# A change to a kernel

A Trainium2 kernel in raw Bass. Each change is traced through the code before it is run; then its result is given, and at the end why.

## The inputs

From the reference program:

~~~python
D_MODEL = 1024
BATCH = 1
SEQ = 2048
DEPTH = 2
DEC_BATCH = 1
DEC_SEQ = 32
PAST_LEN = 1024
CHUNK = 64
N_HEADS = 16
HEAD_DIM = 64
N_KV_HEADS = 4
GQA_GROUP = N_HEADS // N_KV_HEADS
ATTN_WIDTH = N_HEADS * HEAD_DIM
KV_WIDTH = N_KV_HEADS * HEAD_DIM
WINDOW = 128
WINDOW_CHUNKS = WINDOW // CHUNK
POOL_WIDTH = D_MODEL
POOL_WINDOWS = (2, 4, 8, 16)
N_POOL_GROUPS = len(POOL_WINDOWS)
POOL_GROUP_WIDTH = POOL_WIDTH // N_POOL_GROUPS
POOL_HIST = max(POOL_WINDOWS) - 1
N_POOL_LAYERS = (DEPTH + 1) // 2
N_ATTN_LAYERS = DEPTH // 2
NORM_EPS = 1e-6
MASK_VALUE = -1e30
kernel_name = "chunk_streaming_pool_swa_hybrid_step"
_drawn_inputs = setup_inputs
def setup_inputs(seed: int = 0) -> dict:
    key = jax.random.key(seed)
    ks = jax.random.split(key, 18)
    nrm = jax.random.normal
    f32 = jnp.float32
    return {
        "x_prompt": nrm(ks[0], (BATCH, SEQ, D_MODEL), f32),
        "x_sample": nrm(ks[1], (DEC_BATCH, DEC_SEQ, D_MODEL), f32),
        "c_prompt": nrm(ks[2], (BATCH, D_MODEL), f32),
        "c_sample": nrm(ks[3], (DEC_BATCH, D_MODEL), f32),
        "cache_pool": nrm(ks[4], (N_POOL_LAYERS, DEC_BATCH, POOL_HIST, POOL_WIDTH), f32),
        "cache_k": nrm(ks[5], (N_ATTN_LAYERS, DEC_BATCH, min(WINDOW, PAST_LEN), N_KV_HEADS, HEAD_DIM), f32),
        "cache_v": nrm(ks[6], (N_ATTN_LAYERS, DEC_BATCH, min(WINDOW, PAST_LEN), N_KV_HEADS, HEAD_DIM), f32),
        "norm_g": 1.0 + 0.1 * nrm(ks[7], (DEPTH, D_MODEL), f32),
        "ada_w": 0.5 * D_MODEL ** -0.5 * nrm(ks[8], (DEPTH, D_MODEL, 3 * D_MODEL), f32),
        "ada_b": 0.02 * nrm(ks[9], (DEPTH, 3 * D_MODEL), f32),
        "pool_w_in": D_MODEL ** -0.5 * nrm(ks[10], (N_POOL_LAYERS, D_MODEL, 2 * POOL_WIDTH), f32),
        "pool_w_grp": POOL_GROUP_WIDTH ** -0.5 * nrm(ks[11], (N_POOL_LAYERS, N_POOL_GROUPS, POOL_GROUP_WIDTH, POOL_GROUP_WIDTH), f32),
        "pool_scale": 1.0 + 0.1 * nrm(ks[12], (N_POOL_LAYERS, POOL_WIDTH), f32),
        "pool_w_out": POOL_WIDTH ** -0.5 * nrm(ks[13], (N_POOL_LAYERS, POOL_WIDTH, D_MODEL), f32),
        "attn_w_in": D_MODEL ** -0.5 * nrm(ks[14], (N_ATTN_LAYERS, D_MODEL, 2 * ATTN_WIDTH + 2 * KV_WIDTH), f32),
        "attn_sinks": nrm(ks[15], (N_ATTN_LAYERS, N_HEADS), f32),
        "attn_w_out": ATTN_WIDTH ** -0.5 * nrm(ks[16], (N_ATTN_LAYERS, ATTN_WIDTH, D_MODEL), f32),
        "final_g": 1.0 + 0.1 * nrm(ks[17], (D_MODEL,), f32),
    }
def setup_inputs(seed=0):
    import zlib
    import numpy as np
    out = dict(_drawn_inputs(seed))
    spreads = {}
    factors = {'cache_pool': 2.731, 'pool_scale': 3.215, 'attn_sinks': 8.0}
    for name, (base, spread) in spreads.items():
        noise = np.random.default_rng([zlib.crc32(name.encode()), seed]).standard_normal(out[name].shape)
        drawn = base * np.exp(spread * noise) if base else spread * noise
        out[name] = __import__('jax').numpy.asarray(drawn.astype(out[name].dtype))
    for name, factor in factors.items():
        out[name] = (out[name] * factor).astype(out[name].dtype)
    return out
~~~

## The kernel

This version passes the check below. Parts that the changes do not touch are left out, as marked.

~~~python
from contextlib import ExitStack
import concourse.bass as bass
from concourse import mybir
F32 = mybir.dt.float32
F32R = mybir.dt.float32r
I32 = mybir.dt.int32
ALU = mybir.AluOpType
ACT = mybir.ActivationFunctionType
AX_X = mybir.AxisListType.X
P = 128
D_MODEL = 1024
KT = D_MODEL // P
SEQ = 2048
PART = 512
PARTS = SEQ // PART
SAMPLE = 32
COLS = PART + SAMPLE
TILES = PART // P
GROUPS = 4
WINDOWS = (2, 4, 8, 16)
HIST = 16
HEADS = 16
HEAD_DIM = 64
WINDOW = 128
EPS = 1e-6
BIG = 1e33
RING = 4
AHEAD = 2
LOWEST = -3e38
U_PROMPT = 2 * HIST
U_SAMPLE = U_PROMPT + PART + 2 * HIST
U_COLS = U_SAMPLE + SAMPLE
S_COLS = HIST + PART + HIST + SAMPLE
K_CACHE = WINDOW + PART
K_NEW = K_CACHE + WINDOW
K_COLS = K_NEW + SAMPLE
R_ADA_B, R_NORM, R_FINAL, R_POOL, R_C, R_ALL = 0, 48, 64, 72, 80, 96
def slope(h):
    return 2.0 ** (-8.0 * (h + 1) / HEADS)
def spans(c0, w):
    out = []
    if c0 < PART:
        out.append((c0, min(w, PART - c0), 0))
    if c0 + w > PART:
        s = max(c0, PART)
        out.append((s, c0 + w - s, 1))
    return out
class Schedule:
    def __init__(self):
        self.tiles, self.units, self.items, self.steps = [], [], [], []
        self.last_unit = {}
        for l in range(2):
            for n in range(3 * KT):
                self.tiles.append(("ada", l, n))
        for j in range(AHEAD):
            self.steps.append(("W", j))
        for l in range(2):
            for n in range(3 * KT):
                j = 3 * KT * l + n
                self.steps.append(("W", j + AHEAD))
                self.steps.append(("ADA", j))
            self.steps.append(("MOD", l))
        for p in range(PARTS):
            self.part(p)
        self.steps = [s for s in self.steps if s[0] != "W" or s[1] < len(self.tiles)]
        seen = {}
        for u in self.units:
            for kind in (u["kind"], "proj" if u["kind"] in ("u", "gate", "kv", "q", "agate") else None,
                         "anygate" if u["kind"] in ("gate", "agate") else None):
                if kind:
                    u["nth_" + kind] = seen.get(kind, 0) + 1
                    seen[kind] = seen.get(kind, 0) + 1
    def unit_group(self, p, tile, kind, **more):
        s = self.steps
        j = len(self.tiles)
        self.tiles.append(tile)
        s.append(("W", j + AHEAD))
        made = []
        for b, (c0, w) in enumerate(self.blocks(p)):
            made.append(self.unit(p, j, kind, b, c0, w, **more))
        self.last_unit[j] = made[-1]
        return made
    def unit(self, p, j, kind, b, c0, w, **more):
        self.units.append(dict(u=len(self.units), p=p, j=j, kind=kind, b=b, c0=c0, w=w, **more))
        return len(self.units) - 1
    def blocks(self, p):
        return [(0, COLS // 2), (COLS // 2, COLS // 2)] if p == 0 else [(0, PART)]
    def part(self, p):
        s = self.steps
        n_tok = TILES + (p == 0)
        if p == 0:
            for t in range(2):
                s.append(("XL", p, t))
        for t in range(n_tok):
            s.append(("XT", p, t))
            if t + 2 < n_tok:
                s.append(("XL", p, t + 2))
        for k in range(KT):
            s.append(("HS", p, k))
        if p + 1 < PARTS:
# ... lines 101 to 120 left out
        for g in range(GROUPS):
# ... lines 122 to 136 left out
            j = len(self.tiles)
            self.tiles.append(("grp", g))
            s.append(("W", j + AHEAD))
            for m in range(2):
                for b, (c0, w) in enumerate(self.blocks(p)):
                    u = self.unit(p, j, "z", b, c0, w, n=2 * g + m, g=g, m=m)
                    s.append(("U", u))
                    s.extend(late)
                    late = [("E1", u)]
                    self.last_unit[j] = u
            s.extend(late)
        if p in (0, PARTS - 1):
            s.append(("PS", p))
        late = []
        for n in range(KT):
            for u in self.unit_group(p, ("pout", n), "out", n=n, layer=0):
                s.append(("U", u))
                s.append(("E1", u))
                s.extend(late)
                late = [("E2", u)]
        s.extend(late)
        norm[0], layer = 0, 1
        kinds = [(0, 1), (2, 3)] + ([(4,)] if p == 0 else [])
        queue = []
        def item(g, hp, tiles):
            a = len(self.items)
            self.items.append(dict(a=a, p=p, g=g, hp=hp, tiles=tiles, sample=tiles == (4,)))
            return a
        def tick(a):
            if a is not None:
                if self.items[a]["tiles"][0] in (0,):
# ... lines 168 to 216 left out
def trunk_kernel(nc, I, O):
    sched = Schedule()
    tiles, units, items, steps = sched.tiles, sched.units, sched.items, sched.steps
    with ExitStack() as ctx:
        def sb(name, shape, dt=F32):
            return ctx.enter_context(nc.sbuf_tensor(name, shape, dt))
        def ps(name, shape):
            return ctx.enter_context(nc.psum_tensor(name, shape, F32))
        def sem(name):
            return ctx.enter_context(nc.semaphore(name))
# ... lines 227 to 229 left out
        w_hi, w_lo = sb("w_hi", [P, RING, KT * P], F32R), sb("w_lo", [P, RING, KT * P], F32R)
        w_raw = sb("w_raw", [P, 2, KT * P])
        x_in = sb("x_in", [P, 2, D_MODEL])
        work = sb("work", [P, 2, 4 * 256])
        pt_hi, pt_lo = sb("pt_hi", [P, 1024], F32R), sb("pt_lo", [P, 1024], F32R)
        q_st = sb("q_st", [P, 4, COLS], F32R)
        kv_t = sb("kv_t", [P, WINDOW + COLS])
# ... lines 237 to 242 left out
        bias = sb("bias", [P, 4, 2 * WINDOW])
        dist = sb("dist", [P, 2 * WINDOW])
# ... lines 245 to 248 left out
        nat = sb("nat", [P, P])
        ident, ones = sb("ident", [P, P]), sb("ones", [P, P])
        prm_rows, prm = sb("prm_rows", [P, P]), sb("prm", [P, R_ALL])
        hist_rows = x_in[0:HIST - 1, 0, :]
        c_t, c_s = sb("c_t", [P, 16]), sb("c_s", [P, 16])
        c_st = sb("c_st", [P, KT, 4], F32R)
        mod = sb("mod", [P, 2, 3 * KT, 2])
        gain = sb("gain", [P, 2, KT, 2])
        shift_st = sb("shift_st", [P, 2, KT, 4], F32R)
# ... lines 258 to 267 left out
        flat = work[:, :, :].rearrange("p a b -> p (a b)")
        u_rows = [flat[:, i * U_COLS:(i + 1) * U_COLS] for i in range(2)]
        win = flat[:, 2 * U_COLS:2 * U_COLS + S_COLS]
        diag = flat[:, 0:5 * P].rearrange("p (t c) -> p t c", t=5)
        og = acc[:, 0:256]
        h_half = sq[0:HEAD_DIM, 0:PART]
        ps_u = [ps(f"ps_u{i}", [P, 512]) for i in range(3)]
        ps_s, ps_t, ps_o = ps("ps_s", [P, 2, 512]), ps("ps_t", [P, 2, 512]), ps("ps_o", [P, 512])
        s_flat = ps_s[:, :, :].rearrange("p a b -> p (a b)")
        t_flat = ps_t[:, :, :].rearrange("p a b -> p (a b)")
        const_loaded = sem("const_loaded")
        pool_const, dve_const = sem("pool_const"), sem("dve_const")
        raw_loaded = [sem("raw_loaded0"), sem("raw_loaded1")]
        w_hi_ready, w_lo_ready, ada_done = sem("w_hi_ready"), sem("w_lo_ready"), sem("ada_done")
        prm_turned, prm_ready, c_tanh, c_ready, mod_ready = (
            sem("prm_turned"), sem("prm_ready"), sem("c_tanh"), sem("c_ready"), sem("mod_ready"))
        x_loaded = [sem("x_loaded0"), sem("x_loaded1")]
# ... lines 285 to 307 left out
        y_stored = [sem("y_stored0"), sem("y_stored1")]
        dve_chain, act_chain = sem("dve_chain"), sem("act_chain")
        def tile_used(eng, j):
            if j < 6 * KT:
                eng.wait_ge(ada_done, j + 1)
            else:
                eng.wait_ge(unit_done, sched.last_unit[j] + 1)
        loads, per_slot = [], [0, 0]
        for j, t in enumerate(tiles):
            per_slot[j % 2] += 32 if t[0] == "kv" else 16
            loads.append(per_slot[j % 2])
        width = [2 * 2 * P if t[0] == "grp" else KT * P for t in tiles]
        xt = [s for s in steps if s[0] == "XT"]
        xt_at = {s[1:]: n for n, s in enumerate(xt)}
# ... lines 322 to 331 left out
        def nat_free(eng, key):
            before = sum(nat_size[k] for k in nat_order[:nat_order.index(key)])
            if before:
                eng.wait_ge(nat_stored, before)
        def norms(p, r):
            return 3 * p + r + 1
        def cols(p):
            return COLS if p == 0 else PART
        def tok_span(t):
            return (COLS - P, P - SAMPLE) if t == TILES else (t * P, 0)
        def item_blocks(it):
            out = []
            for n, t in enumerate(it["tiles"]):
                for e in range(2):
                    out.append((2 * n + e, t, e, WINDOW if (it["p"] == 0 and t == 0) else 0))
            return out
        def span_of(it):
            if it["sample"]:
                return 0, 4 * SAMPLE
            return (256 if (it["p"] == 0 and it["tiles"][0] == 0) else 0), 1024
        block = ctx.enter_context(nc.Block())
        @block.sync
        def _(sp):
            def load_tile(j):
                t = tiles[j]
                dst = w_raw[:, j % 2, :].rearrange("p (k n) -> p k n", k=KT)
                if j >= 2:
                    sp.wait_ge(w_hi_ready, j - 1)
                    sp.wait_ge(w_lo_ready, j - 1)
                s = raw_loaded[j % 2]
                if t[0] == "ada":
                    sp.dma_start(dst, I["ada_w"][t[1]].rearrange("(k p) n -> p k n", p=P)[:, :, t[2] * P:(t[2] + 1) * P]).then_inc(s, 16)
                elif t[0] == "pin":
                    sp.dma_start(dst, I["pool_w_in"][0].rearrange("(k p) n -> p k n", p=P)[:, :, t[1] * P:(t[1] + 1) * P]).then_inc(s, 16)
                elif t[0] == "grp":
                    sp.dma_start(w_raw[:, j % 2, 0:4 * P].rearrange("p (k n) -> p k n", k=2),
                                 I["pool_w_grp"][0, t[1]].rearrange("(k p) n -> p k n", p=P)).then_inc(s, 16)
                elif t[0] == "pout":
                    sp.dma_start(dst, I["pool_w_out"][0].rearrange("(k p) n -> p k n", p=P)[:, :, t[1] * P:(t[1] + 1) * P]).then_inc(s, 16)
                elif t[0] == "aout":
                    sp.dma_start(dst, I["attn_w_out"][0].rearrange("(k p) n -> p k n", p=P)[:, :, t[1] * P:(t[1] + 1) * P]).then_inc(s, 16)
                elif t[0] == "ain":
                    sp.dma_start(dst, I["attn_w_in"][0].rearrange("(k p) n -> p k n", p=P)[:, :, t[1]:t[1] + P]).then_inc(s, 16)
                else:
                    src = I["attn_w_in"][0].rearrange("(k p) n -> p k n", p=P)
                    for half, at in enumerate((1024, 1280)):
                        sp.dma_start(dst[:, :, half * 64:half * 64 + 64],
                                     src[:, :, at + 64 * t[1]:at + 64 * t[1] + 64]).then_inc(s, 16)
            for name, at in (("ada_b", R_ADA_B), ("norm_g", R_NORM), ("final_g", R_FINAL), ("pool_scale", R_POOL),
                             ("c_prompt", R_C), ("c_sample", R_C + KT)):
                a = I[name] if name != "final_g" else I[name].rearrange("(o n) -> o n", o=1)
                rows = a.rearrange("l (k p) -> (l k) p", p=P)
                sp.dma_start(prm_rows[at:at + rows.shape[0], :], rows).then_inc(const_loaded, 16)
            load_tile(0)
            load_tile(1)
            sp.dma_start(hist_rows, I["cache_pool"][0, 0]).then_inc(const_loaded, 16)
            sp.dma_start(sinks[:, :], I["attn_sinks"].to_broadcast([P, HEADS])).then_inc(const_loaded, 16)
            sp.dma_start(kv_cache[:, :, 0:64], I["cache_k"][0, 0]).then_inc(const_loaded, 16)
            sp.dma_start(kv_cache[:, :, 64:128], I["cache_v"][0, 0]).then_inc(const_loaded, 16)
            sp.dma_start(O[6][0, 0, 0:WINDOW - SAMPLE], I["cache_k"][0, 0, SAMPLE:WINDOW]).then_inc(cache_copied, 16)
            sp.dma_start(O[7][0, 0, 0:WINDOW - SAMPLE], I["cache_v"][0, 0, SAMPLE:WINDOW]).then_inc(cache_copied, 16)
            for st in steps:
                if st[0] == "W" and st[1] + 2 < len(tiles):
                    load_tile(st[1] + 2)
                elif st[0] == "XL":
                    _, p, t = st
                    n = xt_at[(p, t)]
                    if n == 0:
                        sp.wait_ge(prm_ready, 2)
                    if n >= 2:
                        sp.wait_ge(x_squared, n - 1)
                    if t == TILES:
                        sp.dma_start(x_in[P - SAMPLE:P, n % 2, :], I["x_sample"][0]).then_inc(x_loaded[n % 2], 16)
                    else:
                        r0 = p * PART + t * P
                        sp.dma_start(x_in[:, n % 2, :], I["x_prompt"][0, r0:r0 + P, :]).then_inc(x_loaded[n % 2], 16)
            sp.wait_ge(cache_copied, 32)
        @block.tensor
        def _(pe):
            free = {"s": [], "t": [], "o": []}
            def claim(bank, *readers):
                for s, v in free[bank]:
                    pe.wait_ge(s, v)
                free[bank] = list(readers)
            def split_product(out, pairs):
                n = 3 * len(pairs)
                i = 0
                for whi, wlo, xhi, xlo in pairs:
                    for w, x in ((whi, xhi), (whi, xlo), (wlo, xhi)):
                        last = nc.tensor.matmul(out, w, x, start=(i == 0), stop=(i == n - 1))
                        i += 1
                return last
# ... lines 424 to 432 left out
            pe.wait_ge(dve_const, 1)
            pe.wait_ge(c_ready, 1)
            for st in steps:
                kind = st[0]
                if kind == "ADA":
                    j = st[1]
                    l, n = tiles[j][1:]
                    if n == 0:
                        claim("os"[l], (mod_ready, l + 1))
                    out = (ps_o[:, 4 * n:4 * n + 4], s_flat[:, 4 * n:4 * n + 4])[l]
                    pe.wait_ge(w_hi_ready, j + 1)
                    pe.wait_ge(w_lo_ready, j + 1)
                    for k in range(KT):
                        for h, w in enumerate((w_hi, w_lo)):
                            last = nc.tensor.matmul(out, w[:, j % RING, k * P:(k + 1) * P], c_st[:, k, :],
                                                    start=(k == 0 and h == 0), stop=(k == KT - 1 and h == 1))
                    last.then_inc(ada_done, 1)
                elif kind == "XT":
                    _, p, t = st
# ... lines 452 to 480 left out
                elif kind == "U":
                    u = units[st[1]]
                    p, j, c0, w = u["p"], u["j"], u["c0"], u["w"]
                    if u["u"] >= 3:
                        v = units[u["u"] - 3]
                        if v["kind"] in ("u", "kv"):
                            pe.wait_ge(biased, v["nth_proj"])
# ... lines 488 to 492 left out
                            pe.wait_ge(y_ready, v["nth_z"])
                        else:
                            pe.wait_ge(x_new, v["nth_out"])
                    pe.wait_ge(w_hi_ready, j + 1)
                    pe.wait_ge(w_lo_ready, j + 1)
                    bank = ps_u[u["u"] % 3]
                    slot = j % RING
                    if u["kind"] == "z":
# ... lines 501 to 506 left out
                    else:
# ... lines 508 to 524 left out
                             xh[:, k, c0:c0 + w], xl[:, k, c0:c0 + w]) for k in range(KT)])
                        if p == 0 and u["b"] == 0 and u["kind"] != "out":
                            l = 0 if u["kind"] in ("u", "gate") else 1
                            pe.wait_ge(mod_ready, l + 1)
                            for k in range(KT):
                                for h, ww in enumerate((w_hi, w_lo)):
                                    last = nc.tensor.matmul(bank[:, 504:508], ww[:, slot, k * P:(k + 1) * P],
                                                            shift_st[:, l, k, :], start=(k == 0 and h == 0),
                                                            stop=(k == KT - 1 and h == 1))
                    last.then_inc(unit_done, 1)
                elif kind == "PS":
                    p = st[1]
                    claim("o", (state_nat, 1 if p == 0 else 2))
# ... lines 538 to 609 left out
                        for n, t in enumerate(it["tiles"]):
# ... lines 611 to 633 left out
        def _(dve):
            n_chain = [0]
            def link(ins):
                n_chain[0] += 1
                ins.then_inc(dve_chain, 1)
                dve.wait_ge(dve_chain, n_chain[0])
            V = nc.vector
# ... lines 641 to 650 left out
            link(last)
            link(V.reciprocal(inv_n[:, :, :], inv_n[:, :, :]))
            dve.wait_ge(pool_const, 3)
            link(V.tensor_copy(dist[:, :], flat[:, 0:2 * WINDOW].bitcast(I32)))
            link(V.scalar_tensor_tensor(out=dist[:, :], in0=dist[:, :], scalar=-1.0, in1=dist[:, :], op0=ALU.mult, op1=ALU.max))
            V.memset(dist[0:64, 192:256], BIG)
            V.memset(dist[64:128, 0:64], BIG).then_inc(dve_const, 1)
            dve.wait_ge(const_loaded, 10 * 16)
            link(V.tensor_scalar(neg_sink[:, :], sinks[:, :], -1.0, None, ALU.mult))
            dve.wait_ge(c_tanh, 1)
            link(V.scalar_tensor_tensor(out=c_s[:, :], in0=c_t[:, :], scalar=1.0, in1=prm[:, R_C:R_C + 16], op0=ALU.add, op1=ALU.mult))
            link(V.tensor_scalar(c_s[:, :], c_s[:, :], 0.5, None, ALU.mult))
            cs = c_s[:, :].rearrange("p (v k) -> p k v", v=2)
            link(V.tensor_copy(c_st[:, :, 0:2], cs))
            V.tensor_tensor(c_st[:, :, 2:4], cs, c_st[:, :, 0:2].bitcast(F32), ALU.subtract).then_inc(c_ready, 1)
            link(V.tensor_scalar(half_ps[:, :], prm[:, R_POOL:R_POOL + KT], 0.5, None, ALU.mult))
            dve.wait_ge(prm_turned, 2)
            V.tensor_copy(u_cache[:, :, 1:HIST], s_flat[:, 0:KT * HIST].rearrange("p (k c) -> p k c", k=KT)[:, :, 0:HIST - 1]).then_inc(prm_ready, 1)
            for st in steps:
                kind = st[0]
                if kind == "MOD":
                    l = st[1]
                    dve.wait_ge(ada_done, 24 * (l + 1))
                    src = (ps_o[:, 0:96], s_flat[:, 0:96])[l].rearrange("p (n h v) -> p n v h", h=2, v=2)
                    link(V.tensor_reduce(mod[:, l], src, AX_X, ALU.add))
                    link(V.tensor_tensor(mod[:, l], mod[:, l],
                                         prm[:, R_ADA_B + 24 * l:R_ADA_B + 24 * (l + 1)].unsqueeze(2).to_broadcast([P, 24, 2]), ALU.add))
                    V.scalar_tensor_tensor(out=gain[:, l], in0=mod[:, l, KT:2 * KT, :], scalar=1.0,
                                           in1=prm[:, R_NORM + KT * l:R_NORM + KT * (l + 1)].unsqueeze(2).to_broadcast([P, KT, 2]),
                                           op0=ALU.add, op1=ALU.mult)
                    link(V.tensor_copy(shift_st[:, l, :, 0:2], mod[:, l, 0:KT, :]))
                    V.tensor_tensor(shift_st[:, l, :, 2:4], mod[:, l, 0:KT, :], shift_st[:, l, :, 0:2].bitcast(F32),
                                    ALU.subtract).then_inc(mod_ready, 1)
                    dve.wait_ge(mod_ready, l + 1)
                elif kind == "XT":
                    _, p, t = st
                    if t % 2 == 1:
# ... lines 688 to 724 left out
                elif kind == "E1":
                    u = units[st[1]]
                    p, c0, w, k = u["p"], u["c0"], u["w"], u["kind"]
                    bank = ps_u[u["u"] % 3]
                    dve.wait_ge(unit_done, u["u"] + 1)
                    if k in ("u", "gate", "kv", "q", "agate"):
                        if p == 0 and u["b"] == 0:
                            V.tensor_reduce(wb[:, u["n"], :], bank[:, 504:508].rearrange("p (h v) -> p v h", h=2), AX_X, ALU.add)
                        dve.wait_ge(rb_ready, 2 * p + (1 if k in ("u", "gate") else 2))
                        V.tensor_tensor(bank[:, 0:w], bank[:, 0:w], rstd_b[:, c0:c0 + w], ALU.mult).then_inc(scaled, 1)
                    elif k == "z":
                        i = u["m"]
# ... lines 737 to 868 left out
                    nb = 2 * len(it["tiles"])
# ... lines 870 to 912 left out
                    nt = len(it["tiles"])
# ... lines 914 to 935 left out
        def _(act):
            A = nc.scalar.activation
# ... lines 938 to 941 left out
            for st in steps:
                kind = st[0]
                if kind == "W":
                    j = st[1]
                    act.wait_ge(raw_loaded[j % 2], loads[j])
                    if j >= RING:
                        tile_used(act, j - RING)
                    A(w_hi[:, j % RING, 0:width[j]], w_raw[:, j % 2, 0:width[j]], ACT.Copy).then_inc(w_hi_ready, 1)
                elif kind == "XT":
                    _, p, t = st
# ... lines 952 to 964 left out
                elif kind == "HS":
                    _, p, k = st
                    if k == 0:
                        act.wait_ge(x_put_dve, xt_dve[(p, TILES - 1)])
                        act.wait_ge(x_put_act, xt_act[(p, TILES if p == 0 else TILES - 2)])
                        act.wait_ge(mod_ready, 1)
                    for c, w, v in spans(0, cols(p)):
                        last = A(h_hi[:, k, c:c + w], x_res[:, k, c:c + w], ACT.Copy, scale=gain[:, 0, k, v:v + 1])
                    last.then_inc(h_hi_ready, 1)
# ... lines 974 to 982 left out
                elif kind == "E1":
# ... lines 984 to 1037 left out
                    else:
                        l, n = u["layer"], u["n"]
                        if u["b"] == len(sched.blocks(p)) - 1:
# ... lines 1041 to 1046 left out
                            else:
                                act.wait_ge(yo_lo, sum(1 for x in items if x["p"] <= p))
                                act.wait_ge(og_ready, sum(1 for x in items if x["p"] <= p))
                            A(sq[:, 0:cols(p)], x_res[:, n, 0:cols(p)], ACT.Square).then_inc(sq_ready, 1)
                            if l == 0:
                                for c, ww, v in spans(0, cols(p)):
                                    last = A(h_hi[:, n, c:c + ww], x_res[:, n, c:c + ww], ACT.Copy, scale=gain[:, 1, n, v:v + 1])
                                last.then_inc(h_hi_ready, 1)
                            else:
# ... lines 1056 to 1105 left out
                    nb = 2 * len(it["tiles"])
# ... lines 1107 to 1132 left out
                    nt = len(it["tiles"])
# ... lines 1134 to 1144 left out
        def _(pool):
            G = nc.gpsimd
            G.memset(ident[:, :], 0.0).then_inc(pool_const, 1)
            pool.wait_ge(pool_const, 1)
            G.affine_select(out=ident[:, :], in_=ident[:, :], compare_op=ALU.not_equal, fill=1.0, base=0,
                            pattern=[[-1, P]], channel_multiplier=1).then_inc(pool_const, 1)
            G.iota(flat[:, 0:2 * WINDOW].bitcast(I32), pattern=[[1, 2 * WINDOW]], base=-WINDOW, channel_multiplier=-1).then_inc(pool_const, 1)
            pool.wait_ge(dve_const, 2)
            split = 0
            for st in steps:
                kind = st[0]
                if kind == "W":
                    j = st[1]
                    split = j + 1
                    pool.wait_ge(w_hi_ready, j + 1)
                    pool.wait_ge(raw_loaded[j % 2], loads[j])
                    G.tensor_tensor(w_lo[:, j % RING, 0:width[j]], w_raw[:, j % 2, 0:width[j]],
                                    w_hi[:, j % RING, 0:width[j]].bitcast(F32), ALU.subtract).then_inc(w_lo_ready, 1)
                elif kind == "NA":
                    _, p, r = st
                    nt = TILES + (p == 0)
# ... lines 1166 to 1196 left out
                elif kind == "SM":
# ... lines 1198 to 1200 left out
                    pool.wait_ge(sink_ready, a + 1)
                    r = slice(P - SAMPLE, P) if it["sample"] else slice(0, P)
                    if it["sample"]:
                        pool.wait_ge(w_lo_ready, split)
                        pool.wait_ge(norm_ready, a)
                        pool.wait_ge(bias_ready, 8 * it["p"] + 2 * it["g"] + it["hp"] + 1)
                    for n, t in enumerate(it["tiles"]):
# ... lines 1208 to 1245 left out
_INS = ['x_prompt', 'x_sample', 'c_prompt', 'c_sample', 'cache_pool', 'cache_k', 'cache_v', 'norm_g', 'ada_w', 'ada_b',
        'pool_w_in', 'pool_w_grp', 'pool_scale', 'pool_w_out', 'attn_w_in', 'attn_sinks', 'attn_w_out', 'final_g']
_KV = (1, 1, WINDOW, 4, HEAD_DIM)
_OUTS = [(1, SEQ, D_MODEL), (1, SAMPLE, D_MODEL), (1, 1, HIST - 1, D_MODEL), _KV, _KV, (1, 1, HIST - 1, D_MODEL), _KV, _KV]
def kernel(**inputs):
# ... lines 1251 to 1255 left out
    for name in _INS:
        a = _np.ascontiguousarray(inputs[name])
        arrays[f"in_{name}_dram"] = a
        ins[name] = nc.dram_tensor(f"in_{name}_dram", a.shape, mybir.dt.from_np(a.dtype), kind="ExternalInput").ap()
    outs = [nc.dram_tensor(f"out_{i}_dram", shape, F32, kind="ExternalOutput").ap() for i, shape in enumerate(_OUTS)]
# ... lines 1261 to 1264 left out
~~~

## The check

Each version is built for the chip and then run in the instruction-level simulator with its race detector on. The run must end, and the outputs must be finite and agree with the reference within bounds. A version can fail by a data race, a semaphore race, a deadlock, NaN or inf, wrong values, a read of memory that it has not written, or a refusal by the build. The simulator fills memory that was never written with NaN and refuses most reads of bytes that still belong to an earlier tile. The race detector takes semaphore waits and drains, with what follows from them, as order. Queue order serves between TensorE's matmuls and transposes, except in the row-tile case below; on another engine it does not order a compute instruction's write after an earlier compute instruction's read, whatever the distance. It also counts as data races, when nothing orders them, two engines on one PSUM bank and 32-partition quadrant, reads included; two matmuls from different row tiles of one tiling mode into one bank and quadrant; and two Pool instructions in which different Q7 cores both read or both write the same 16 partitions, the cores being counted from each operand's start partition. A wait on an engine's compute instruction covers its earlier compute instructions. Most reads of SBUF or PSUM bytes last written under another tensor's name are refused, padding included.

## Change 1, to the kernel above

~~~diff
--- before.py
+++ after.py
@@ -26,6 +26,8 @@
 BIG = 1e33
 RING = 4
 AHEAD = 2
+LANDING = 4
+RIDE = 508
 LOWEST = -3e38
 U_PROMPT = 2 * HIST
 U_SAMPLE = U_PROMPT + PART + 2 * HIST
@@ -49,17 +51,14 @@
     def __init__(self):
         self.tiles, self.units, self.items, self.steps = [], [], [], []
         self.last_unit = {}
-        for l in range(2):
-            for n in range(3 * KT):
-                self.tiles.append(("ada", l, n))
-        for j in range(AHEAD):
-            self.steps.append(("W", j))
-        for l in range(2):
-            for n in range(3 * KT):
-                j = 3 * KT * l + n
-                self.steps.append(("W", j + AHEAD))
-                self.steps.append(("ADA", j))
-            self.steps.append(("MOD", l))
+        self.riders = []
+        for l, what in ((0, 2), (1, 1), (1, 0), (1, 2)):
+            self.riders += [("ada", l, KT * what + n) for n in range(KT)]
+        self.mods = [(0, 1), (0, 0), (0, 2), (1, 1), (1, 0), (1, 2)]
+        self.direct = 2 * KT
+        for what in (1, 0):
+            for n in range(KT):
+                self.tiles.append(("ada", 0, KT * what + n))
         for p in range(PARTS):
             self.part(p)
         self.steps = [s for s in self.steps if s[0] != "W" or s[1] < len(self.tiles)]
@@ -76,10 +75,23 @@
         self.tiles.append(tile)
         s.append(("W", j + AHEAD))
         made = []
+        ride = self.ride(p, kind)
         for b, (c0, w) in enumerate(self.blocks(p)):
             made.append(self.unit(p, j, kind, b, c0, w, **more))
         self.last_unit[j] = made[-1]
+        self.carry(made[-1], ride)
         return made
+    def ride(self, p, kind):
+        if p or not self.riders or kind not in ("u", "gate", "z", "out"):
+            return None
+        r = len(self.tiles)
+        self.tiles.append(self.riders.pop(0))
+        self.steps.append(("W", r + AHEAD))
+        return r
+    def carry(self, u, ride):
+        if ride is not None:
+            self.units[u]["ride"] = ride
+            self.last_unit[ride] = u
     def unit(self, p, j, kind, b, c0, w, **more):
         self.units.append(dict(u=len(self.units), p=p, j=j, kind=kind, b=b, c0=c0, w=w, **more))
         return len(self.units) - 1
@@ -91,10 +103,23 @@
         if p == 0:
             for t in range(2):
                 s.append(("XL", p, t))
-        for t in range(n_tok):
-            s.append(("XT", p, t))
-            if t + 2 < n_tok:
-                s.append(("XL", p, t + 2))
+            for j in range(self.direct):
+                s.append(("ADA", j))
+                if j % 2 == 0 and j // 2 - 1 in range(n_tok):
+                    t = j // 2 - 1
+                    s.append(("XT", p, t))
+                    if t + 2 < n_tok:
+                        s.append(("XL", p, t + 2))
+                if j == KT - 1:
+                    s.append(("MOD", 0, 1))
+            for j in range(AHEAD):
+                s.append(("W", self.direct + j))
+            s.append(("MOD", 0, 0))
+        else:
+            for t in range(n_tok):
+                s.append(("XT", p, t))
+                if t + 2 < n_tok:
+                    s.append(("XL", p, t + 2))
         for k in range(KT):
             s.append(("HS", p, k))
         if p + 1 < PARTS:
@@ -137,16 +162,24 @@
             j = len(self.tiles)
             self.tiles.append(("grp", g))
             s.append(("W", j + AHEAD))
+            rides = [self.ride(p, "z") for m in range(2)]
+            after = [s.pop()] if rides[1] is not None else []
             for m in range(2):
                 for b, (c0, w) in enumerate(self.blocks(p)):
                     u = self.unit(p, j, "z", b, c0, w, n=2 * g + m, g=g, m=m)
+                    if b:
+                        self.carry(u, rides[m])
                     s.append(("U", u))
                     s.extend(late)
                     late = [("E1", u)]
                     self.last_unit[j] = u
+            s.extend(after)
             s.extend(late)
         if p in (0, PARTS - 1):
             s.append(("PS", p))
+        if p == 0:
+            for m in self.mods[2:5]:
+                s.append(("MOD",) + m)
         late = []
         for n in range(KT):
             for u in self.unit_group(p, ("pout", n), "out", n=n, layer=0):
@@ -155,6 +188,8 @@
                 s.extend(late)
                 late = [("E2", u)]
         s.extend(late)
+        if p == 0:
+            s.append(("MOD", 1, 2))
         norm[0], layer = 0, 1
         kinds = [(0, 1), (2, 3)] + ([(4,)] if p == 0 else [])
         queue = []
@@ -249,7 +284,6 @@
         nat = sb("nat", [P, P])
         ident, ones = sb("ident", [P, P]), sb("ones", [P, P])
         prm_rows, prm = sb("prm_rows", [P, P]), sb("prm", [P, R_ALL])
-        hist_rows = x_in[0:HIST - 1, 0, :]
         c_t, c_s = sb("c_t", [P, 16]), sb("c_s", [P, 16])
         c_st = sb("c_st", [P, KT, 4], F32R)
         mod = sb("mod", [P, 2, 3 * KT, 2])
@@ -270,15 +304,21 @@
         win = flat[:, 2 * U_COLS:2 * U_COLS + S_COLS]
         diag = flat[:, 0:5 * P].rearrange("p (t c) -> p t c", t=5)
         og = acc[:, 0:256]
+        c_pairs = c_s[:, :].rearrange("p (v k) -> p k v", v=2)
+        hist_rows = bias[0:HIST - 1, :, :].rearrange("p a b -> p (a b)")
+        offsets = kv_t[:, 0:2 * WINDOW]
+        landing = [w_raw[:, 0, :], w_raw[:, 1, :], work[:, 0, :], work[:, 1, :]]
         h_half = sq[0:HEAD_DIM, 0:PART]
         ps_u = [ps(f"ps_u{i}", [P, 512]) for i in range(3)]
         ps_s, ps_t, ps_o = ps("ps_s", [P, 2, 512]), ps("ps_t", [P, 2, 512]), ps("ps_o", [P, 512])
+        mod_bank = {1: ps_u[0], 0: ps_o}
         s_flat = ps_s[:, :, :].rearrange("p a b -> p (a b)")
         t_flat = ps_t[:, :, :].rearrange("p a b -> p (a b)")
         const_loaded = sem("const_loaded")
         pool_const, dve_const = sem("pool_const"), sem("dve_const")
         raw_loaded = [sem("raw_loaded0"), sem("raw_loaded1")]
-        w_hi_ready, w_lo_ready, ada_done = sem("w_hi_ready"), sem("w_lo_ready"), sem("ada_done")
+        work_loaded = [sem("work_loaded0"), sem("work_loaded1")]
+        w_hi_ready, w_lo_pool, w_lo_dve, ada_done = sem("w_hi_ready"), sem("w_lo_pool"), sem("w_lo_dve"), sem("ada_done")
         prm_turned, prm_ready, c_tanh, c_ready, mod_ready = (
             sem("prm_turned"), sem("prm_ready"), sem("c_tanh"), sem("c_ready"), sem("mod_ready"))
         x_loaded = [sem("x_loaded0"), sem("x_loaded1")]
@@ -308,14 +348,21 @@
         y_stored = [sem("y_stored0"), sem("y_stored1")]
         dve_chain, act_chain = sem("dve_chain"), sem("act_chain")
         def tile_used(eng, j):
-            if j < 6 * KT:
-                eng.wait_ge(ada_done, j + 1)
-            else:
+            if j >= direct:
                 eng.wait_ge(unit_done, sched.last_unit[j] + 1)
-        loads, per_slot = [], [0, 0]
+        direct = sched.direct
+        mod_at = {m: i + 1 for i, m in enumerate(sched.mods)}
+        lo_on_dve = [t[0] == "ada" for t in tiles]
+        def hi_split(eng, j):
+            eng.wait_ge(w_hi_ready, j + 1 - direct)
+        def lo_split(eng, j):
+            n = sum(1 for i in range(direct, j + 1) if lo_on_dve[i] == lo_on_dve[j])
+            eng.wait_ge(w_lo_dve if lo_on_dve[j] else w_lo_pool, n)
+        loads, per_slot = [], {}
         for j, t in enumerate(tiles):
-            per_slot[j % 2] += 32 if t[0] == "kv" else 16
-            loads.append(per_slot[j % 2])
+            slot = j % LANDING if j < direct else j % 2
+            per_slot[slot] = per_slot.get(slot, 0) + (32 if t[0] == "kv" else 16)
+            loads.append(per_slot[slot])
         width = [2 * 2 * P if t[0] == "grp" else KT * P for t in tiles]
         xt = [s for s in steps if s[0] == "XT"]
         xt_at = {s[1:]: n for n, s in enumerate(xt)}
@@ -354,11 +401,14 @@
         def _(sp):
             def load_tile(j):
                 t = tiles[j]
-                dst = w_raw[:, j % 2, :].rearrange("p (k n) -> p k n", k=KT)
-                if j >= 2:
-                    sp.wait_ge(w_hi_ready, j - 1)
-                    sp.wait_ge(w_lo_ready, j - 1)
-                s = raw_loaded[j % 2]
+                slot = j % LANDING if j < direct else j % 2
+                dst = landing[slot].rearrange("p (k n) -> p k n", k=KT)
+                if j >= direct + 2:
+                    hi_split(sp, j - 2)
+                    lo_split(sp, j - 2)
+                elif j >= LANDING:
+                    sp.wait_ge(ada_done, j - LANDING + 1)
+                s = (raw_loaded + work_loaded)[slot]
                 if t[0] == "ada":
                     sp.dma_start(dst, I["ada_w"][t[1]].rearrange("(k p) n -> p k n", p=P)[:, :, t[2] * P:(t[2] + 1) * P]).then_inc(s, 16)
                 elif t[0] == "pin":
@@ -382,8 +432,8 @@
                 a = I[name] if name != "final_g" else I[name].rearrange("(o n) -> o n", o=1)
                 rows = a.rearrange("l (k p) -> (l k) p", p=P)
                 sp.dma_start(prm_rows[at:at + rows.shape[0], :], rows).then_inc(const_loaded, 16)
-            load_tile(0)
-            load_tile(1)
+            for j in range(LANDING):
+                load_tile(j)
             sp.dma_start(hist_rows, I["cache_pool"][0, 0]).then_inc(const_loaded, 16)
             sp.dma_start(sinks[:, :], I["attn_sinks"].to_broadcast([P, HEADS])).then_inc(const_loaded, 16)
             sp.dma_start(kv_cache[:, :, 0:64], I["cache_k"][0, 0]).then_inc(const_loaded, 16)
@@ -391,13 +441,13 @@
             sp.dma_start(O[6][0, 0, 0:WINDOW - SAMPLE], I["cache_k"][0, 0, SAMPLE:WINDOW]).then_inc(cache_copied, 16)
             sp.dma_start(O[7][0, 0, 0:WINDOW - SAMPLE], I["cache_v"][0, 0, SAMPLE:WINDOW]).then_inc(cache_copied, 16)
             for st in steps:
-                if st[0] == "W" and st[1] + 2 < len(tiles):
+                if st[0] == "ADA" and st[1] + LANDING < direct + 2:
+                    load_tile(st[1] + LANDING)
+                elif st[0] == "W" and st[1] + 2 < len(tiles):
                     load_tile(st[1] + 2)
                 elif st[0] == "XL":
                     _, p, t = st
                     n = xt_at[(p, t)]
-                    if n == 0:
-                        sp.wait_ge(prm_ready, 2)
                     if n >= 2:
                         sp.wait_ge(x_squared, n - 1)
                     if t == TILES:
@@ -436,16 +486,14 @@
                 kind = st[0]
                 if kind == "ADA":
                     j = st[1]
-                    l, n = tiles[j][1:]
-                    if n == 0:
-                        claim("os"[l], (mod_ready, l + 1))
-                    out = (ps_o[:, 4 * n:4 * n + 4], s_flat[:, 4 * n:4 * n + 4])[l]
-                    pe.wait_ge(w_hi_ready, j + 1)
-                    pe.wait_ge(w_lo_ready, j + 1)
+                    n = tiles[j][2]
+                    if j == 0:
+                        claim("o", (mod_ready, 2))
+                    slot = j % LANDING
+                    pe.wait_ge((raw_loaded + work_loaded)[slot], loads[j])
                     for k in range(KT):
-                        for h, w in enumerate((w_hi, w_lo)):
-                            last = nc.tensor.matmul(out, w[:, j % RING, k * P:(k + 1) * P], c_st[:, k, :],
-                                                    start=(k == 0 and h == 0), stop=(k == KT - 1 and h == 1))
+                        last = nc.tensor.matmul(mod_bank[n // KT][:, 2 * n:2 * n + 2], landing[slot][:, k * P:(k + 1) * P], c_pairs[:, k, :],
+                                                start=(k == 0), stop=(k == KT - 1))
                     last.then_inc(ada_done, 1)
                 elif kind == "XT":
                     _, p, t = st
@@ -481,6 +529,8 @@
                 elif kind == "U":
                     u = units[st[1]]
                     p, j, c0, w = u["p"], u["j"], u["c0"], u["w"]
+                    if u["u"] == 0:
+                        pe.wait_ge(mod_ready, mod_at[(0, 1)])
                     if u["u"] >= 3:
                         v = units[u["u"] - 3]
                         if v["kind"] in ("u", "kv"):
@@ -493,8 +543,8 @@
                             pe.wait_ge(y_ready, v["nth_z"])
                         else:
                             pe.wait_ge(x_new, v["nth_out"])
-                    pe.wait_ge(w_hi_ready, j + 1)
-                    pe.wait_ge(w_lo_ready, j + 1)
+                    hi_split(pe, j)
+                    lo_split(pe, j)
                     bank = ps_u[u["u"] % 3]
                     slot = j % RING
                     if u["kind"] == "z":
@@ -525,12 +575,20 @@
                              xh[:, k, c0:c0 + w], xl[:, k, c0:c0 + w]) for k in range(KT)])
                         if p == 0 and u["b"] == 0 and u["kind"] != "out":
                             l = 0 if u["kind"] in ("u", "gate") else 1
-                            pe.wait_ge(mod_ready, l + 1)
+                            pe.wait_ge(mod_ready, mod_at[(l, 0)])
                             for k in range(KT):
                                 for h, ww in enumerate((w_hi, w_lo)):
                                     last = nc.tensor.matmul(bank[:, 504:508], ww[:, slot, k * P:(k + 1) * P],
                                                             shift_st[:, l, k, :], start=(k == 0 and h == 0),
                                                             stop=(k == KT - 1 and h == 1))
+                    if "ride" in u:
+                        r = u["ride"]
+                        hi_split(pe, r)
+                        lo_split(pe, r)
+                        for k in range(KT):
+                            for h, ww in enumerate((w_hi, w_lo)):
+                                last = nc.tensor.matmul(bank[:, RIDE:RIDE + 4], ww[:, r % RING, k * P:(k + 1) * P],
+                                                        c_st[:, k, :], start=(k == 0 and h == 0), stop=(k == KT - 1 and h == 1))
                     last.then_inc(unit_done, 1)
                 elif kind == "PS":
                     p = st[1]
@@ -651,7 +709,7 @@
             link(last)
             link(V.reciprocal(inv_n[:, :, :], inv_n[:, :, :]))
             dve.wait_ge(pool_const, 3)
-            link(V.tensor_copy(dist[:, :], flat[:, 0:2 * WINDOW].bitcast(I32)))
+            link(V.tensor_copy(dist[:, :], offsets.bitcast(I32)))
             link(V.scalar_tensor_tensor(out=dist[:, :], in0=dist[:, :], scalar=-1.0, in1=dist[:, :], op0=ALU.mult, op1=ALU.max))
             V.memset(dist[0:64, 192:256], BIG)
             V.memset(dist[64:128, 0:64], BIG).then_inc(dve_const, 1)
@@ -660,28 +718,44 @@
             dve.wait_ge(c_tanh, 1)
             link(V.scalar_tensor_tensor(out=c_s[:, :], in0=c_t[:, :], scalar=1.0, in1=prm[:, R_C:R_C + 16], op0=ALU.add, op1=ALU.mult))
             link(V.tensor_scalar(c_s[:, :], c_s[:, :], 0.5, None, ALU.mult))
-            cs = c_s[:, :].rearrange("p (v k) -> p k v", v=2)
-            link(V.tensor_copy(c_st[:, :, 0:2], cs))
-            V.tensor_tensor(c_st[:, :, 2:4], cs, c_st[:, :, 0:2].bitcast(F32), ALU.subtract).then_inc(c_ready, 1)
+            link(V.tensor_copy(c_st[:, :, 0:2], c_pairs))
+            V.tensor_tensor(c_st[:, :, 2:4], c_pairs, c_st[:, :, 0:2].bitcast(F32), ALU.subtract).then_inc(c_ready, 1)
             link(V.tensor_scalar(half_ps[:, :], prm[:, R_POOL:R_POOL + KT], 0.5, None, ALU.mult))
             dve.wait_ge(prm_turned, 2)
             V.tensor_copy(u_cache[:, :, 1:HIST], s_flat[:, 0:KT * HIST].rearrange("p (k c) -> p k c", k=KT)[:, :, 0:HIST - 1]).then_inc(prm_ready, 1)
             for st in steps:
                 kind = st[0]
                 if kind == "MOD":
-                    l = st[1]
-                    dve.wait_ge(ada_done, 24 * (l + 1))
-                    src = (ps_o[:, 0:96], s_flat[:, 0:96])[l].rearrange("p (n h v) -> p n v h", h=2, v=2)
-                    link(V.tensor_reduce(mod[:, l], src, AX_X, ALU.add))
-                    link(V.tensor_tensor(mod[:, l], mod[:, l],
-                                         prm[:, R_ADA_B + 24 * l:R_ADA_B + 24 * (l + 1)].unsqueeze(2).to_broadcast([P, 24, 2]), ALU.add))
-                    V.scalar_tensor_tensor(out=gain[:, l], in0=mod[:, l, KT:2 * KT, :], scalar=1.0,
-                                           in1=prm[:, R_NORM + KT * l:R_NORM + KT * (l + 1)].unsqueeze(2).to_broadcast([P, KT, 2]),
-                                           op0=ALU.add, op1=ALU.mult)
-                    link(V.tensor_copy(shift_st[:, l, :, 0:2], mod[:, l, 0:KT, :]))
-                    V.tensor_tensor(shift_st[:, l, :, 2:4], mod[:, l, 0:KT, :], shift_st[:, l, :, 0:2].bitcast(F32),
-                                    ALU.subtract).then_inc(mod_ready, 1)
-                    dve.wait_ge(mod_ready, l + 1)
+                    _, l, what = st
+                    ns = slice(KT * what, KT * (what + 1))
+                    if (l, what) in sched.mods[:2]:
+                        dve.wait_ge(ada_done, KT * mod_at[(l, what)])
+                        src = mod_bank[what][:, 2 * KT * what:2 * KT * (what + 1)].rearrange("p (n v) -> p n v", v=2)
+                    else:
+                        src = mod[:, l, ns, :]
+                    add = V.tensor_tensor(mod[:, l, ns, :], src,
+                                          prm[:, R_ADA_B + 24 * l + KT * what:R_ADA_B + 24 * l + KT * (what + 1)]
+                                          .unsqueeze(2).to_broadcast([P, KT, 2]), ALU.add)
+                    if what == 0:
+                        link(add)
+                        link(V.tensor_copy(shift_st[:, l, :, 0:2], mod[:, l, ns, :]))
+                        V.tensor_tensor(shift_st[:, l, :, 2:4], mod[:, l, ns, :], shift_st[:, l, :, 0:2].bitcast(F32),
+                                        ALU.subtract).then_inc(mod_ready, 1)
+                    elif what == 1:
+                        link(add)
+                        V.scalar_tensor_tensor(out=gain[:, l], in0=mod[:, l, ns, :], scalar=1.0,
+                                               in1=prm[:, R_NORM + KT * l:R_NORM + KT * (l + 1)].unsqueeze(2).to_broadcast([P, KT, 2]),
+                                               op0=ALU.add, op1=ALU.mult).then_inc(mod_ready, 1)
+                    else:
+                        add.then_inc(mod_ready, 1)
+                    dve.wait_ge(mod_ready, mod_at[(l, what)])
+                elif kind == "W":
+                    j = st[1]
+                    if lo_on_dve[j]:
+                        hi_split(dve, j)
+                        dve.wait_ge(raw_loaded[j % 2], loads[j])
+                        V.tensor_tensor(w_lo[:, j % RING, 0:width[j]], w_raw[:, j % 2, 0:width[j]],
+                                        w_hi[:, j % RING, 0:width[j]].bitcast(F32), ALU.subtract).then_inc(w_lo_dve, 1)
                 elif kind == "XT":
                     _, p, t = st
                     if t % 2 == 1:
@@ -727,6 +801,9 @@
                     p, c0, w, k = u["p"], u["c0"], u["w"], u["kind"]
                     bank = ps_u[u["u"] % 3]
                     dve.wait_ge(unit_done, u["u"] + 1)
+                    if "ride" in u:
+                        l, n = tiles[u["ride"]][1:]
+                        link(V.tensor_reduce(mod[:, l, n, :], bank[:, RIDE:RIDE + 4].rearrange("p (h v) -> p v h", h=2), AX_X, ALU.add))
                     if k in ("u", "gate", "kv", "q", "agate"):
                         if p == 0 and u["b"] == 0:
                             V.tensor_reduce(wb[:, u["n"], :], bank[:, 504:508].rearrange("p (h v) -> p v h", h=2), AX_X, ALU.add)
@@ -944,8 +1021,7 @@
                 if kind == "W":
                     j = st[1]
                     act.wait_ge(raw_loaded[j % 2], loads[j])
-                    if j >= RING:
-                        tile_used(act, j - RING)
+                    tile_used(act, j - RING)
                     A(w_hi[:, j % RING, 0:width[j]], w_raw[:, j % 2, 0:width[j]], ACT.Copy).then_inc(w_hi_ready, 1)
                 elif kind == "XT":
                     _, p, t = st
@@ -967,7 +1043,7 @@
                     if k == 0:
                         act.wait_ge(x_put_dve, xt_dve[(p, TILES - 1)])
                         act.wait_ge(x_put_act, xt_act[(p, TILES if p == 0 else TILES - 2)])
-                        act.wait_ge(mod_ready, 1)
+                        act.wait_ge(mod_ready, mod_at[(0, 1)])
                     for c, w, v in spans(0, cols(p)):
                         last = A(h_hi[:, k, c:c + w], x_res[:, k, c:c + w], ACT.Copy, scale=gain[:, 0, k, v:v + 1])
                     last.then_inc(h_hi_ready, 1)
@@ -1049,6 +1125,7 @@
                                 act.wait_ge(og_ready, sum(1 for x in items if x["p"] <= p))
                             A(sq[:, 0:cols(p)], x_res[:, n, 0:cols(p)], ACT.Square).then_inc(sq_ready, 1)
                             if l == 0:
+                                act.wait_ge(mod_ready, mod_at[(1, 1)])
                                 for c, ww, v in spans(0, cols(p)):
                                     last = A(h_hi[:, n, c:c + ww], x_res[:, n, c:c + ww], ACT.Copy, scale=gain[:, 1, n, v:v + 1])
                                 last.then_inc(h_hi_ready, 1)
@@ -1148,18 +1225,20 @@
             pool.wait_ge(pool_const, 1)
             G.affine_select(out=ident[:, :], in_=ident[:, :], compare_op=ALU.not_equal, fill=1.0, base=0,
                             pattern=[[-1, P]], channel_multiplier=1).then_inc(pool_const, 1)
-            G.iota(flat[:, 0:2 * WINDOW].bitcast(I32), pattern=[[1, 2 * WINDOW]], base=-WINDOW, channel_multiplier=-1).then_inc(pool_const, 1)
+            G.iota(offsets.bitcast(I32), pattern=[[1, 2 * WINDOW]], base=-WINDOW, channel_multiplier=-1).then_inc(pool_const, 1)
             pool.wait_ge(dve_const, 2)
             split = 0
             for st in steps:
                 kind = st[0]
                 if kind == "W":
                     j = st[1]
-                    split = j + 1
-                    pool.wait_ge(w_hi_ready, j + 1)
+                    if lo_on_dve[j]:
+                        continue
+                    split = j
+                    hi_split(pool, j)
                     pool.wait_ge(raw_loaded[j % 2], loads[j])
                     G.tensor_tensor(w_lo[:, j % RING, 0:width[j]], w_raw[:, j % 2, 0:width[j]],
-                                    w_hi[:, j % RING, 0:width[j]].bitcast(F32), ALU.subtract).then_inc(w_lo_ready, 1)
+                                    w_hi[:, j % RING, 0:width[j]].bitcast(F32), ALU.subtract).then_inc(w_lo_pool, 1)
                 elif kind == "NA":
                     _, p, r = st
                     nt = TILES + (p == 0)
@@ -1201,7 +1280,7 @@
                     pool.wait_ge(sink_ready, a + 1)
                     r = slice(P - SAMPLE, P) if it["sample"] else slice(0, P)
                     if it["sample"]:
-                        pool.wait_ge(w_lo_ready, split)
+                        lo_split(pool, split)
                         pool.wait_ge(norm_ready, a)
                         pool.wait_ge(bias_ready, 8 * it["p"] + 2 * it["g"] + it["hp"] + 1)
                     for n, t in enumerate(it["tiles"]):
~~~

### Trace

1. Hunks in order.
- Constants `LANDING = 4`, `RIDE = 508`.
- `Schedule.__init__`: 16 direct ada tiles (layer 0, scale then shift), 32 riders, `mods` of six entries.
- `unit_group`, `ride`, `carry`: extra tiles whose matmuls sit on a unit in part 0.
- `part`: ADA interleaved with XT/XL, W 16 and 17, MOD entries moved, z rides with one W deferred.
- Buffers: `hist_rows` moves to `bias`, iota to `kv_t`, landing slots are `w_raw` 0/1 and `work` 0/1; `mod_bank` is `ps_u[0]` and `ps_o`.
- Semaphores: `work_loaded` x2, `w_lo_pool`, `w_lo_dve`; helpers `hi_split`, `lo_split`.
- SP loads, PE ADA in plain fp32, PE `U` with rides, DVE MOD / W / E1, ACT W and two mod waits, Pool W and SM wait.

2. Tile counts. The rider list is 4 x 8 = 32. Part 0 has 8 "u" groups, 8 "gate" groups, 4 x 2 z rides and 8 layer-0 "out" groups: 32, if the partly hidden `part` loop makes two u and two gate tiles per group. The first 24 cover (0,2), (1,1), (1,0). `for m in self.mods[2:5]` follows the last `s.extend(late)`, so every rider's E1 precedes its MOD. The last eight are (1,2), and that MOD follows the out E1s. Counts agree.

3. W numbering. Direct tiles get no W. W 16 and 17 come explicitly, then tile j emits W j+2, starting at 18. Each index appears once, rising, so `w_hi_ready >= j + 1 - direct` counts correctly: tile 16 needs 1, tile 17 needs 2.

4. Landing slots on SP. At start tiles 0..3 go to slots 0..3. `ADA j` loads j+4 while j+4 < 18, so j = 0..13 load 4..17. Tile 4 waits `ada_done` 1, tile 15 waits 12 (tile 11, slot 3). Tiles 16 and 17 use slots 0 and 1 and wait 13 and 14, covering tiles 12 and 13 there. Tile 18 waits the hi and lo splits of 16. `loads`: slot 0 reaches 64 at tile 12 and 80 at tile 16. Among tiles 0..17 no two DMAs of one semaphore overlap, so each count names one load; the Trainium skill's DMA page advises one semaphore per in-flight slot. That holds.

5. Does the XL order block SP? After `XT 0`, XL 2 waits `x_squared` 1 before load 7 is issued. XT 0 needs x tile 0 and PE past ADA 2, whose load was issued at start. A middle trip, XT 3 after ADA 8, asks for tile 8, loaded at ADA 4. No cycle appears. The removed `prm_ready` wait protected `hist_rows` in `x_in`; those rows now lie in `bias`, [15, 1024], so `x_in` is free.

6. PE ADA. Tiles 0..7 have n = 8..15 and write `ps_u[0]` columns 16..31; tiles 8..15 have n = 0..7 and write `ps_o` 0..15. MOD (0,1) waits `ada_done` 8 and reads `ps_u[0][:, 16:32]`; PE is then on `ps_o`. U 0 waits `mod_ready` 1 before reusing `ps_u[0]`. MOD (0,0) waits 16. The `ps_o` claim waits `mod_ready` 2. Both operands are F32 and the output is PSUM, two columns: legal. `c_s` is finished before `c_ready`, since its two writes are linked. `link` on the wait chain also orders `c_st`.

7. Does XT need `ps_o` while ADA holds it? A claim there would deadlock on `mod_ready` 2. Its lines are left out; eight 128-column turns fill two banks, which fits `ps_s` or `ps_t`, and nothing printed names `ps_o`. For `ps_s`, the old ADA 24 wrote it after DVE's `u_cache` read, and its printed order came through `claim`; the registration is in unseen lines that the diff leaves unchanged.

8. RING of four. W j+4 on ACT waits for tile j's last unit. In `unit_group`, W j+2 and W j+3 need tiles j-2 and j-1, whose units belong to earlier groups. For z: tile j, rides j+1 and j+2 give W j+2, j+3, j+4, and the last would wait for z's own units. `after = [s.pop()]` moves it behind them. The last unit waits `y_ready` for the unit three back, whose E1 is already listed. No cycle. DVE's `w_lo` write waits `w_hi_ready`, and ACT has waited `unit_done`, so PE's reads of the old tile are covered.

9. Lo counts. For an ada tile n counts only DVE tiles from 16 on; for the others only Pool tiles. Each semaphore has one incrementing engine. `split = j` is only a Pool tile. SP's refill waits the right one and also `w_hi_ready`, so both readers of `w_raw` are done.

10. Ride in PSUM. In part 0 w is 272, so 508:512 is clear of data and of 504:508. Its start flag clears written-bits of the bank, not data, by the Trainium skill's PSUM page; the earlier groups are complete. DVE reads it after `unit_done` and before `scaled`, so for u and gate ACT cannot yet be reading. For z and out the other reader's lines are left out; PE frees these banks on `y_ready` and `x_new` alone.

11. Mod consumers. `mod_at`: (0,1)=1, (0,0)=2, (0,2)=3, (1,1)=4, (1,0)=5, (1,2)=6. ACT's HS waits 1, layer 1 gain waits 4, PE shift products wait 2 or 5. The riders' reductions are linked before the in-place add, and the adds before gain and shift are linked. `what == 2` ends with its own wait.

12. Moved scratch. Iota writes `kv_t` columns 0:256 of 672, read under `pool_const` 3. History rows are written by DMA in `bias` before PE reads; `const_loaded` totals remain ten.

13. Is `work` free of the landing reads when `diag` is first written? Tiles 14 and 15 lie in `work[:, 0]` and `work[:, 1]`, and `diag` is `flat[:, 0:640]`. DVE is covered by MOD (0,0), which waits `ada_done` 16, and anything after `unit_done` 1 is covered by PE order. Pool's W 17 leads back only to `ada_done` 14. If Pool writes `diag` in NA with a wait on squares alone, tile 14's read and that write are unordered. The writer and its waits are left out, so this stays open. The same holds for any scratch the XT squares use.

14. Weighing. No printed line fails: counts, slots, operands and PSUM order close. The riskiest new access is the DMA landing in `work` against the first `diag` write; the only printed closure is `dve.wait_ge(ada_done, KT * mod_at[(l, what)])`, valid if that write follows DVE. The forecast is a pass, with a data race on `work` as the leading alternative.

Verdict before the run: it passes the check (chance of passing: 60 in 100).

### Result

The version passed the check.

## Why change 1 passed

A near version failed with a data race:

~~~text
PsumBankConflict: PSUM bank conflict (core 0): DVE READ(ps_o) and the earlier PE WRITE(ps_o) both use PSUM bank 7, partitions 0-31, and nothing orders them: the earlier instruction is PE instruction #105 and engine DVE is only synchronized with PE instructions through #97.
Prior Instruction I-1032 :  PE Matmult out=[dt.float32@ps_o_set:[[512, 128], [1, 2]]] in=[dt.float32@c_s_set+7:[[16, 128], [8, 2]], dt.float32@w_raw_set+896:[[2048, 128], [1, 128]]] start_tensor_calc=False stop_tensor_calc=True tile_size=(128, 128) tile_position=(0, 0)  update:S[ada_done]++1
[cut]
~~~

From that version to this one:

~~~diff
--- before.py
+++ after.py
@@ -164,4 +164,5 @@
             s.append(("W", j + AHEAD))
             rides = [self.ride(p, "z") for m in range(2)]
+            after = [s.pop()] if rides[1] is not None else []
             for m in range(2):
                 for b, (c0, w) in enumerate(self.blocks(p)):
@@ -173,4 +174,5 @@
                     late = [("E1", u)]
                     self.last_unit[j] = u
+            s.extend(after)
             s.extend(late)
         if p in (0, PARTS - 1):
@@ -310,4 +312,5 @@
         ps_u = [ps(f"ps_u{i}", [P, 512]) for i in range(3)]
         ps_s, ps_t, ps_o = ps("ps_s", [P, 2, 512]), ps("ps_t", [P, 2, 512]), ps("ps_o", [P, 512])
+        mod_bank = {1: ps_u[0], 0: ps_o}
         s_flat = ps_s[:, :, :].rearrange("p a b -> p (a b)")
         t_flat = ps_t[:, :, :].rearrange("p a b -> p (a b)")
@@ -490,5 +493,5 @@
                     pe.wait_ge((raw_loaded + work_loaded)[slot], loads[j])
                     for k in range(KT):
-                        last = nc.tensor.matmul(ps_o[:, 2 * n:2 * n + 2], landing[slot][:, k * P:(k + 1) * P], c_pairs[:, k, :],
+                        last = nc.tensor.matmul(mod_bank[n // KT][:, 2 * n:2 * n + 2], landing[slot][:, k * P:(k + 1) * P], c_pairs[:, k, :],
                                                 start=(k == 0), stop=(k == KT - 1))
                     last.then_inc(ada_done, 1)
@@ -527,4 +530,6 @@
                     u = units[st[1]]
                     p, j, c0, w = u["p"], u["j"], u["c0"], u["w"]
+                    if u["u"] == 0:
+                        pe.wait_ge(mod_ready, mod_at[(0, 1)])
                     if u["u"] >= 3:
                         v = units[u["u"] - 3]
@@ -726,5 +731,5 @@
                     if (l, what) in sched.mods[:2]:
                         dve.wait_ge(ada_done, KT * mod_at[(l, what)])
-                        src = ps_o[:, 2 * KT * what:2 * KT * (what + 1)].rearrange("p (n v) -> p n v", v=2)
+                        src = mod_bank[what][:, 2 * KT * what:2 * KT * (what + 1)].rearrange("p (n v) -> p n v", v=2)
                     else:
                         src = mod[:, l, ns, :]
~~~

The change lets VectorE read scale sums in `MOD (0, 1)` while TensorE goes on to the shift tiles. The reader waits only for `ada_done` 8, so tile 8's matmuls may run during the read.

The near version kept both sets in `ps_o`. Its message names the write: output at the start of `ps_o`, k = 7, first `w_raw` slot, updating `ada_done`. That is tile 8's last matmul. VectorE was synchronized through #97 and the write is #105, exactly `KT` = 8 matmuls later. The reader is likely the `MOD (0, 1)` add. Disjoint columns do not help. The message states that both use bank 7, partitions 0-31, unordered; the Trainium skill's PSUM page says to guard by bank and quadrant and reports an error and wrong data on trn2.

Here `mod_bank = {1: ps_u[0], 0: ps_o}` puts the scale sums in another bank. Since `ps_u[0]` is also the first unit's bank, `pe.wait_ge(mod_ready, mod_at[(0, 1)])` holds unit 0 until the read is done. For `ps_o`, `MOD (0, 0)` waits for `ada_done` 16, the last direct tile.

The kernel before change 1 waited for all 24 tiles of a layer before reading their bank, and layer 1 used `s_flat`.

The trace in hindsight. The forecast was right. Step 6 decided it: it separates `ps_u[0]` from `ps_o` and cites the wait of unit 0. Step 8 also closes the z order; without the deferred `W`, a deadlock is likely. The near version also lacks it, but its message reports only the data race, so the run shown does not test this.

Step 13 is false in "Pool's W 17 leads back only to `ada_done` 14": tile 17 is the first rider, so `lo_on_dve[17]` makes Pool `continue`. Pool's last direct-phase link is W 16, whose load waited for `ada_done` 13.

Steps 2, 7, 10 and 13 rested on left-out lines. The pass settles, for the simulator only, the `ps_o` claim in step 7, the z and out readers in step 10, and the `work` scratch ordering in step 13.

To carry over. When a change splits a PSUM result into parts read at different times, check that a part still being written by TensorE lies in another bank than the part VectorE reads, and that the next user of each bank waits for its reader.
